# A change to a kernel

A Trainium2 kernel in Tile. Each change is traced through the code before it is run; then its result is given, and at the end why.

## The inputs

From the reference program:

~~~python
D_MODEL = 1024
BATCH = 1
SEQ = 128
DEPTH = 1
DEC_BATCH = 1
DEC_SEQ = 1024
PAST_LEN = 128
GRID_W = 64
D_RNN = 1024
N_LRU_HEADS = 4
LRU_HEAD_DIM = D_RNN // N_LRU_HEADS
LRU_C = 8.0
CONV_W = 4
CONV_LEFT = 2
CONV_RIGHT = 1
D_FNET = 512
N_FNET_GROUPS = 8
FNET_GROUP_DIM = D_FNET // N_FNET_GROUPS
N_IN = 2 * D_RNN + D_FNET + 2 * D_MODEL
D_FF = ((8 * D_MODEL + 3 * 256 - 1) // (3 * 256)) * 256
EPS = 1e-6
kernel_name = "hybrid_rglru_fnet_diffusion_step"
_drawn_inputs = setup_inputs
def setup_inputs(seed: int = 0) -> dict:
    key = jax.random.key(seed)
    ks = jax.random.split(key, 26)
    f32 = jnp.float32
    nrm = lambda k, s, sc: jax.random.normal(k, s, f32) * sc
    u = jax.random.uniform(ks[15], (DEPTH, 2, D_RNN), f32, minval=0.9, maxval=0.999)
    a0 = u ** (1.0 / LRU_C)
    lru_lambda = jnp.log(a0) - jnp.log1p(-a0)
    return {
        "x_prompt": nrm(ks[0], (BATCH, SEQ, D_MODEL), 1.0),
        "x_sample": nrm(ks[1], (DEC_BATCH, DEC_SEQ, D_MODEL), 1.0),
        "state_lru": nrm(ks[2], (DEC_BATCH, DEPTH, 2, D_RNN), 0.5),
        "c": nrm(ks[3], (DEC_BATCH, D_MODEL), 1.0),
        "c_ctx": nrm(ks[4], (D_MODEL,), 1.0),
        "norm1_g": 1.0 + nrm(ks[5], (DEPTH, D_MODEL), 0.02),
        "norm2_g": 1.0 + nrm(ks[6], (DEPTH, D_MODEL), 0.02),
        "ada_w": nrm(ks[7], (DEPTH, D_MODEL, 6 * D_MODEL), 0.02),
        "ada_b": nrm(ks[8], (DEPTH, 6 * D_MODEL), 0.02),
        "w_in": nrm(ks[9], (DEPTH, D_MODEL, N_IN), D_MODEL ** -0.5),
        "b_in": nrm(ks[10], (DEPTH, N_IN), 0.02),
        "conv_w": nrm(ks[11], (DEPTH, CONV_W, D_RNN), CONV_W ** -0.5),
        "conv_b": nrm(ks[12], (DEPTH, D_RNN), 0.02),
        "lru_wa": nrm(ks[13], (DEPTH, 2, N_LRU_HEADS, LRU_HEAD_DIM, LRU_HEAD_DIM), LRU_HEAD_DIM ** -0.5),
        "lru_ba": nrm(ks[14], (DEPTH, 2, D_RNN), 0.02),
        "lru_wx": nrm(ks[16], (DEPTH, 2, N_LRU_HEADS, LRU_HEAD_DIM, LRU_HEAD_DIM), LRU_HEAD_DIM ** -0.5),
        "lru_bx": nrm(ks[17], (DEPTH, 2, D_RNN), 0.02),
        "lru_lambda": lru_lambda,
        "w_lru_out": nrm(ks[18], (DEPTH, D_RNN, D_MODEL), D_RNN ** -0.5),
        "w_fnet_out": nrm(ks[19], (DEPTH, D_FNET, D_MODEL), D_FNET ** -0.5),
        "w_out": nrm(ks[20], (DEPTH, D_MODEL, D_MODEL), D_MODEL ** -0.5),
        "ffn_w_in": nrm(ks[21], (DEPTH, D_MODEL, 2 * D_FF), D_MODEL ** -0.5),
        "ffn_w_out": nrm(ks[22], (DEPTH, D_FF, D_MODEL), D_FF ** -0.5),
        "final_g": 1.0 + nrm(ks[23], (D_MODEL,), 0.02),
    }
def setup_inputs(seed=0):
    import zlib
    import numpy as np
    out = dict(_drawn_inputs(seed))
    spreads = {}
    factors = {'norm1_g': 4.608, 'norm2_g': 7.801, 'lru_ba': 8.0, 'lru_bx': 7.469, 'final_g': 2.907}
    for name, (base, spread) in spreads.items():
        noise = np.random.default_rng([zlib.crc32(name.encode()), seed]).standard_normal(out[name].shape)
        drawn = base * np.exp(spread * noise) if base else spread * noise
        out[name] = __import__('jax').numpy.asarray(drawn.astype(out[name].dtype))
    for name, factor in factors.items():
        out[name] = (out[name] * factor).astype(out[name].dtype)
    return out
~~~

## The kernel

This version passes the check below. Parts that the changes do not touch are left out, as marked.

~~~python
import math
import sys
from contextlib import ExitStack
import numpy as np
import concourse.bass as bass
import concourse.tile as tile
from concourse import mybir
from concourse._compat import with_exitstack
F32 = mybir.dt.float32
F32R = mybir.dt.float32r
AF = mybir.ActivationFunctionType
ALU = mybir.AluOpType
PSUM = bass.MemoryType.PSUM
DRAM = bass.MemoryType.DRAM
P = 128
D = 1024
KD = D // P
LAT = 1024
CTX = 128
T = LAT + CTX
CH = T // 3
H = T // 2
# ... lines 23 to 30 stand in the diff
EPS = 1e-6
NT = 33
MARGIN = 2.0
_VECS = [("n1g", 8), ("n2g", 8), ("fg", 8), ("b_in", 36), ("cw", 32), ("cb", 8), ("ba", 16), ("bx", 16),
         ("lam", 16), ("st", 16), ("ada_b", 48), ("c", 16)]
# ... lines 36 to 40 left out
    return ap.rearrange("p (c n) -> p c n", c=3)
class Step:
    def __init__(self, t, pe, post=None, pieces=(), pre=None, before=None, quiet=False):
        self.t, self.pe, self.post, self.pieces, self.pre, self.before = t, pe, post, list(pieces), pre, before
        self.quiet, self.after = quiet, None
# ... lines 46 to 52 stand in the diff
    lp = ctx.enter_context(tc.tile_pool(name="lp", bufs=4))
    tp = ctx.enter_context(tc.tile_pool(name="tp", bufs=NT))
    sm = ctx.enter_context(tc.tile_pool(name="sm", bufs=2))
    psa = ctx.enter_context(tc.tile_pool(name="psa", bufs=2, space=PSUM))
    dr = ctx.enter_context(tc.tile_pool(name="dr", bufs=1, space=DRAM))
    pools, open_pools = {}, {}
    def open_pool(key, *defs, **kw):
        for g in reversed(open_pools.pop(key, [])):
            g.__exit__(None, None, None)
        gs = [tc.tile_pool(name=n, bufs=b, reuse_waits="tile", **kw) for n, b in defs]
        for (n, _), g in zip(defs, gs):
            pools[n.rstrip("0123456789")] = g.__enter__()
        open_pools[key] = gs
    def close_pools():
        for key in list(open_pools):
            open_pool(key)
    scope = {"w": 0}
    def scope_w(n):
        scope["w"] = n
        open_pool("w", *([("wraw%d" % n, 4), ("who%d" % n, 5)] if n == 1 else [("wraw%d" % n, 3), ("whl%d" % n, 3)]))
# ... lines 73 to 75 left out
    held = []
# ... lines 77 to 79 left out
    def TT(name, dt=F32, shape=(P, T)):
        t = tp.tile(list(shape), dt, name=name, tag="T")
        held.append(t)
        return t
    def LL(name, shape=(P, T)):
        return lp.tile(list(shape), F32, name=name, tag="L")
    def Z(name="z"):
        return pools["psz"].tile([P, 3, 512], F32, name=name, tag="z")
    def G(name="g"):
        return pools["psg"].tile([P, 2, 512], F32, name=name, tag="g")
    def A(name="a"):
        return psa.tile([P, 512], F32, name=name, tag="a")
# ... lines 92 to 94 left out
    sgb_d = dr.tile([KD, P, T], F32, name="sgb_d")
    gbob_d = dr.tile([KD, P, T], F32, name="gbob_d")
# ... lines 97 to 116 left out
    def V(name, i=0, n=1):
# ... lines 118 to 140 left out
    pieces, scopes = [], []
    state = {"dma": 0, "prep": 0}
    raws, hls = {}, {}
    class Item:
        def __init__(self, dma, prep, scope):
            self.dma, self.prep, self.scope = dma, prep, scope
    def raw_tile():
        return pools["wraw"].tile([P, 1024], F32, name="wr", tag="wr")
    def piece_dma(i):
        src = pieces[i]
# ... lines 151 to 156 left out
    cost = {"A": 0.0, "D": 0.0}
    def piece_prep(i):
        if isinstance(pieces[i], Item):
            hls[i] = pieces[i].prep()
            return
        r = raws.pop(i)
        h = pools["whl"].tile([P, 2, 1024], F32R, name="hl", tag="hl")
        nc_a.copy(h[:, 0], r)
        nc_v.tensor_sub(h[:, 1], r, h[:, 0].bitcast(F32))
        hls[i] = h
        cost["A"] += 1.1
        cost["D"] += 1.25
    def advance(dma_to, prep_to):
        end = next((i for i in range(state["prep"], len(pieces)) if scopes[i] != scope["w"]), len(pieces))
        prep_to = min(prep_to, end)
        dma_to = min(dma_to, end)
        while state["prep"] < prep_to:
            if state["dma"] <= state["prep"]:
                piece_dma(state["dma"])
                state["dma"] += 1
            piece_prep(state["prep"])
            state["prep"] += 1
# ... lines 179 to 186 stand in the diff
            for i, (w, xx) in enumerate(passes):
                for c in range(3):
                    nc_t.matmul(ps[:, c, :CH], w, xx[:, c * CH:(c + 1) * CH],
                                start=(k == first and i == 0), stop=(k == last and i == 2))
    def split(src, hi, lo, eng=None):
        (eng or nc_v.tensor_copy)(hi, src)
        nc_v.tensor_sub(lo, src, hi.bitcast(F32))
    def token_tiles(lo, hi):
        out = []
        for a in range(lo, hi, P):
            n = min(P, hi - a)
            out.append((a + n - P, P - n, a, n))
        return out
    def stat_mean(acc, *spans):
        st = A("st")
        for t, (a, _, _, _) in enumerate(q for s in spans for q in token_tiles(*s)):
            nc_t.matmul(st[:, 2 * t:2 * t + 2], acc[:, a:a + P], omean[:], start=True, stop=True)
# ... lines 204 to 212 left out
    def stat_bcast(rr, dst, skip=None):
# ... lines 214 to 226 left out
        nc_v.tensor_tensor(na, nl, lam, op=ALU.min)
# ... lines 228 to 230 left out
        nc_v.tensor_scalar(e2, ey, 2.0, None, op0=ALU.add)
# ... lines 232 to 244 left out
        nc_v.tensor_scalar(pm, nl, 0.0, None, op0=ALU.max)
        nc_v.scalar_tensor_tensor(spp, ser, 2.0, pm, op0=ALU.mult, op1=ALU.add)
        nc_v.tensor_scalar(spn, spp, -8.0, None, op0=ALU.mult)
        nc_v.tensor_scalar(spp, spp, 8.0, None, op0=ALU.mult)
    hhi, hlo = [None] * KD, [None] * KD
    def ada_split(q):
        hl = []
# ... lines 252 to 261 left out
        ps = A("adaps")
# ... lines 263 to 304 left out
    bg = []
    def drain(n=0):
        while len(bg) > n:
            bg.pop(0)[0]()
    def zpost_sigmoid_spill(dst, bi):
        def post(ps, m):
            s = TT("sg")
            nc_a.activation(v3(s[:]), ps[:, :, :CH], AF.Sigmoid, bias=V("b_in", bi + m))
            nc_p.dma_start(dst[m], s[:])
            cost["A"] += 1.3
        return post
    def zstep(piece, post, m, hi=None, lo=None, free=False):
        box = {}
        def pe(hl):
            ps = Z()
            box["ps"] = ps
            mm3(ps, hl[0], lambda k: k, range(KD), hi or hhi, lo or hlo, 0, KD - 1)
            if free:
                (hi or hhi).clear()
                (lo or hlo).clear()
# ... lines 325 to 366 left out
    def xr_post(ps, b):
# ... lines 368 to 370 left out
        bias = V("b_in", b)
# ... lines 372 to 375 left out
        cw = [V("cw", 8 * k + b) for k in range(4)]
# ... lines 377 to 389 left out
    def gate_steps(b):
        box = {}
        steps = []
        hd = b // 2
        for g in range(4):
            def pe(hl, g=g):
                ps = Z()
                box["ps"] = ps
                if g == 0:
                    box["hl"] = hl[0]
                mm3(ps, box["hl"], lambda k, g=g: 2 * g + k - 2 * hd, (2 * hd, 2 * hd + 1), xchi, xclo,
                    2 * hd, 2 * hd + 1)
            def post(g=g):
                t = TT(f"g{b}_{g}")
                d = g // 2
                nc_a.activation(v3(t[:]), box["ps"][:, :, :CH], AF.Sigmoid,
                                bias=V("ba" if g % 2 == 0 else "bx", 8 * d + b))
                box["g", g] = t
                cost["A"] += 1.3
                if g == 3:
                    bg.extend(lru_tasks(b, box))
                    if b % 2 == 1:
                        for q in (b - 1, b):
                            del xchi[q], xclo[q]
            steps.append(Step(2.95, pe, post, [gatew[b // 2, b % 2]] if g == 0 else [], quiet=g < 3))
        return steps
    def lru_tasks(b, box):
# ... lines 417 to 437 left out
        def f_scan(d):
# ... lines 439 to 444 left out
            else:
# ... lines 446 to 449 left out
                nc_v.tensor_tensor_scan(rv(sq[d], LAT, T), rv(a[d], LAT, T), rv(r[d], LAT, T), 0.0,
                                        op0=ALU.mult, op1=ALU.add)
                nc_v.tensor_copy(stt[:, 8 + b:9 + b], sq[d][:, LAT:LAT + 1])
        def f_rec():
            nc_v.tensor_add(sq[0], sq[0], sq[1])
        def f_p():
            nc_v.tensor_mul(sq[0], sq[0], e["gel"])
            nc_p.dma_start(p_d[b], sq[0][:])
            del xc[b]
            for q in (a, sq, r, gi):
                q.clear()
            box.clear()
            e.clear()
        seq = [(f_load, 0, 0)]
        for f, ca, cd in ((f_exp, 1.35, 0), (f_tanh, 1.35, 0), (f_ix, 0, 1.35), (f_sq, 0, 0.7), (f_m2, 0, 1.35),
                          (f_sqrt, 1.3, 0), (f_scan, 0, 3.1)):
            for d in range(2):
                seq.append(((lambda f=f, d=d: f(d)), ca, cd))
        seq.append((f_rec, 0, 1.35))
        seq.append((f_p, 0, 1.35))
        return seq
# ... lines 471 to 489 stand in the diff
                    rh = hl_k[:, 0, (k % 4) * 256:(k % 4) * 256 + 256]
                    rl = hl_k[:, 1, (k % 4) * 256:(k % 4) * 256 + 256]
                    th, tl = hhi[k][:, t * P:(t + 1) * P], hlo[k][:, t * P:(t + 1) * P]
                    nc_t.matmul(ps, th, rh, start=(k == 0), stop=False)
                    nc_t.matmul(ps, th, rl, start=False, stop=False)
                    nc_t.matmul(ps, tl, rh, start=False, stop=(k == KD - 1))
# ... lines 496 to 502 stand in the diff
                nc_v.tensor_add(xs[t // 4][:, t % 4:t % 4 + n, :], z, bias.to_broadcast([P, n, 256]))
            cost["D"] += 3.5
# ... lines 505 to 633 stand in the diff
            t = LL("pl")
            nc_s.dma_start(t[:], p_d[k])
            lbox["p", k] = t
        def g(k):
            if k + 1 < KD:
# ... lines 639 to 646 stand in the diff
        q = lbox.pop(("gbob", m))
        nc_v.tensor_mul(v3(s[:]), ps[:, :, :CH], v3(s[:]))
        nc_v.tensor_add(s, s, q)
        for h in range(2):
            sc = s[:, h * H:(h + 1) * H]
            t = mx[h][m] = TT("mx", F32R, (P, 2, H))
            nc_a.copy(t[:, 0], sc)
            nc_v.tensor_sub(t[:, 1], sc, t[:, 0].bitcast(F32))
        cost["D"] += 4.2
        cost["A"] += 1.4
    x2 = [None] * KD
    acc2 = {}
    def resid(dst, ps, gq, m, src, lo, hi):
        e = min(hi, LAT)
        nc_v.scalar_tensor_tensor(dst[:, lo:e], ps[:, :e - lo], mods[:, gq, 0, m:m + 1], src[:, lo:e],
                                  op0=ALU.mult, op1=ALU.add)
        if e < hi:
            nc_v.scalar_tensor_tensor(dst[:, e:hi], ps[:, e - lo:hi - lo], mods[:, gq, 1, m:m + 1], src[:, e:hi],
                                      op0=ALU.mult, op1=ALU.add)
# ... lines 666 to 669 left out
    def accum_sq(m, lo, hi, add, new=None):
# ... lines 671 to 679 left out
    def mm_half(ps, w, ks, xs, first=True, last=True):
# ... lines 681 to 688 left out
    def wo_step(m, half):
        box = {}
        lo = half * H
        def pe(hl):
            if half == 0:
                w = hl[0]
                if m >= 5:
                    lbox["wo", m] = w
            else:
                w = lbox.pop(("wo", m)) if m >= 5 else hl[0]
            ps = box["ps"] = G()
            mm_half(ps, lambda e, k: w[:, e, k * P:(k + 1) * P], range(KD), lambda k: (mx[half][k][:, 0], mx[half][k][:, 1]))
            if m == (4 if half else KD - 1):
                mx[half][:] = [None] * KD
                if half:
                    scope_w(1)
        def post():
            src = lbox.pop(("x", m, half))
# ... lines 707 to 721 left out
        def pre():
# ... lines 723 to 732 left out
    def norm2_bcast(half):
# ... lines 734 to 739 left out
        dst, skip = [], []
# ... lines 741 to 754 left out
        def f(k):
            norm2_scale(k, 0)
            t = bop[k] = TT("b1", F32R, (P, 2, H))
            o = x2[k][:, :H]
            nc_a.activation(t[:, 0], o, AF.Identity, bias=mods[:, 1, 0, k:k + 1])
            nc_v.scalar_tensor_tensor(t[:, 1], o, mods[:, 1, 0, k:k + 1], t[:, 0].bitcast(F32), op0=ALU.add,
                                      op1=ALU.subtract)
            norm2_shift(k, 0)
        return [((lambda k=k: f(k)), 1.6, 1.6) for k in (1, 5, 2, 6, 3, 7, 0, 4)]
    def norm2_tasks1():
        def f(q):
            for k in (q, q + 4):
                norm2_scale(k, 1)
                norm2_shift(k, 1)
            b12, b2 = x2[q][:, H:], x2[q + 4][:, H:]
            t = b22[q] = TT("b22", F32R, (P, 2, H))
            nc_a.copy(t[:, 0], b2)
            nc_v.tensor_sub(x2[q][:, :H], b12, x2[q][:, :H])
            nc_v.tensor_sub(b12, b2, b12)
            nc_v.tensor_sub(t[:, 1], b2, t[:, 0].bitcast(F32))
        def g(q):
            b2 = x2[q + 4][:, H:]
            nc_v.tensor_sub(b2, b2, x2[q][:, :H])
            nc_v.tensor_sub(x2[q + 4][:, :H], x2[q + 4][:, :H], b2)
            for k in (q, q + 4):
                thi[k] = TT("thi", F32R, (P, 2, H))
                tlo[k] = TT("tlo", F32R, (P, 2, H))
                split(two(x2[k][:]), thi[k], tlo[k][:], nc_a.copy)
                x2[k] = None
# ... lines 784 to 788 left out
        def f(k):
            if name == "B11":
                return bop[k][:, 0], bop[k][:, 1]
            if name == "B21":
                return bop[k + 4][:, 0], bop[k + 4][:, 1]
            if name == "B22":
                return b22[k][:, 0], b22[k][:, 1]
            q, c = {"T1": (k, 0), "T3": (k, 1), "T4": (k + 4, 0), "T2": (k + 4, 1)}[name]
            return thi[q][:, c], tlo[q][:, c]
# ... lines 798 to 803 left out
    def unit_items(j, rest):
# ... lines 805 to 812 left out
        def parts(src):
# ... lines 814 to 843 left out
        tail = [Item(no, lambda: parts(un.x[:, 512:]), 1), Item(no, lambda: parts(un.x[:, 0:512]), 1),
                Item(no, lambda: parts(un.a2[:, 512:]), 1), Item(no, s4_, 1)]
        return s2 + tail if rest else head + s2 + a12 + tail
    def unit_steps(j, rest=None, W=None):
# ... lines 848 to 851 left out
            def pe(hl):
                if first:
                    setattr(un, grp, G())
                w = hl[0]
                mm_half(getattr(un, grp), lambda e, k: w[:, e, k * P:(k + 1) * P], range(4), x_of(x), first)
# ... lines 857 to 868 left out
            nc_v.tensor_add(two(un.w1[:, 0:H]), ps("be"), two(un.w1[:, 0:H]))
# ... lines 870 to 897 left out
        for n, item in zip(order, items):
            grp, x, first, post = todo[n]
# ... lines 900 to 913 left out
    def fo_step(gi, m):
# ... lines 915 to 917 left out
        box = {}
        def pe(hl):
            ps = Z()
            box["ps"] = ps
            if m % per == 0:
                fbox["w"] = hl[0]
            mm3(ps, fbox["w"], lambda j: (m % per) * n + j - js[0], js, shi, slo, js[0], js[-1])
        def post():
            resid2(x2[m], box["ps"], 3, m, x2[m])
            resid(x2[m], box["ps"][:, 2, :], 3, m, x2[m], 768, T)
            cost["D"] += 1.6
            nxt = GRPS[gi + 1]
            if m % 2 == 0 and m // 2 < len(nxt):
                s_load(nxt[m // 2])
            if m % 2 == 1 and m // 2 < len(nxt):
                s_split(nxt[m // 2])
            if m == KD - 1:
                for j in js:
                    del shi[j], slo[j]
        def pre():
# ... lines 938 to 940 left out
        return Step(1.47 * n, pe, post, [w_ff[gi - 1, m // 2] if n == 4 else w_ff2[m // 4]] if m % per == 0 else [],
                    pre=pre)
    SPANS = ((640, T), (0, CH), (CH, 640))
    def last_step(si, ms):
        lo, hi = SPANS[si]
        js = GRPS[-1]
        box = {}
# ... lines 948 to 969 left out
        def post():
            for b, m in enumerate(ms):
                resid(x2[m], box["ps"][:, b, :], 3, m, x2[m], lo, hi)
            for m in ms:
                accum_sq(m, lo, hi, nc_v.tensor_add if (si == 2 and m > 5) or (si == 1 and m > 5) else nc_p.tensor_add, TT)
        return Step(0.0, pe, post, [w_ff[len(GRPS) - 2, q] for q in range(3)] if si == 0 and ms[0] == 0 else [])
    def final_bcast(si):
        lo, hi = SPANS[si]
        a = A("bc")
        nb["bc"] = a
        stat_bcast(nb["rr"], [a[:, t * P:(t + 1) * P] for t in range((hi - lo) // P)])
    def final_out(si, groups=((0,), (1,), (2,), (3,), (4,), (5,), (6,), (7,)), bc=None):
        lo, hi = SPANS[si]
        bc = nb["bc"] if bc is None else bc
        for ks in groups:
            t = TT("yt", shape=(P, len(ks), hi - lo))
            for i, k in enumerate(ks):
                nc_v.scalar_tensor_tensor(t[:, i], x2[k][:, lo:hi], V("fg", k), bc[:, :hi - lo], op0=ALU.mult,
                                          op1=ALU.mult)
            nc_s.dma_start(y_out[ks[0]:ks[-1] + 1, :, lo:hi].rearrange("k p n -> p k n"), t[:])
    steps = []
    for m in range(KD):
        steps.append(zstep(w_in[8 + m], yr_post, m))
    gbp = zpost_sigmoid_spill(sgb_d, 28)
    gap = zpost_sigmoid_spill(sga_d, 20)
# ... lines 995 to 1001 stand in the diff
        steps.append(g())
# ... lines 1003 to 1020 stand in the diff
    wo1[6].cap, wo1[7].cap = 1, 0
    steps += wo1
    wo2 = [wo_step(m, 1) for m in (7, 6, 5, 0, 1, 2, 3, 4)]
    wo2[0].cap, wo2[1].cap = 0, 1
    wo2[1].before = lambda: norm2_sum(0)
    p1 = wo2[1].pe
    wo2[1].pe = lambda hl: (p1(hl), norm2_bcast(0))
    wo2[2].before = lambda: (bg.extend(norm2_tasks0()), drain(7))
    for q, n in ((3, 5), (4, 4), (5, 3), (6, 2), (7, 0)):
        wo2[q].before = lambda n=n: drain(n)
    for q in wo2:
        q.quiet = True
    steps += wo2
    pu = [unit_steps(j, None, (lambda: TT("w1")) if j > 1 else (lambda: LL("w1"))) for j in range(NPRE)]
    order = [(0, 1), (1, 1), (0, 2), (1, 2), (2, 1), (3, 1), (2, 2), (4, 1), (3, 2), (5, 1), (4, 2), (5, 2)]
    pre_items = {}
    for i, (j, n) in enumerate(order):
# ... lines 1038 to 1046 left out
        elif i < 10:
            st.before = lambda n=9 - i: drain(n)
        steps.append(st)
    steps[-1].before = drain
# ... lines 1051 to 1073 left out
    for gi, js in enumerate(GRPS):
        if gi + 1 < len(GRPS):
            for m in range(KD):
                steps.append(fo_step(gi, m))
            if gi == 0:
                steps[-KD].before = lambda: open_pool("z", ("psz2", 2), space=PSUM)
            continue
        for si in range(3):
            ss = [last_step(si, ms) for ms in ((0, 1, 2), (3, 4, 5), (6, 7))]
            if si == 0:
                ss[0].before = acc2.clear
            elif si == 1:
                ss[1].before = lambda: nb.update(rr=stat_sum(acc2["a"], *SPANS[0]))
                q1 = ss[1].pe
                ss[1].pe = lambda hl, p1=q1: (p1(hl), final_bcast(0))
                ss[2].before = lambda: final_out(0)
            else:
                q1 = ss[1].pe
                ss[1].pe = lambda hl, p1=q1: (p1(hl), final_bcast(1))
                ss[2].before = lambda: final_out(1, [(0, 1), (2, 3)])
            steps += ss
    ends = []
    for s in steps:
        pieces.extend(s.pieces)
# ... lines 1098 to 1105 stand in the diff
    x_load(0, 1)
    zz = [None] * 4
    accs = {}
    def square(k):
        if k == 0:
            accs["a"] = LL("acc")
            nc_a.activation(accs["a"], x[0], AF.Square)
        else:
            sq = LL("sq")
            nc_a.activation(sq, x[k], AF.Square)
            (nc_p if k < 6 else nc_v).tensor_add(accs["a"], accs["a"], sq)
    def bias_row(q0):
        ps = A("bw")
        for q in (q0, q0 + 1):
            n = 0
            for k in range(KD):
                for i in range(2):
                    nc_t.matmul(ps[:4, (q - q0) * P:(q - q0 + 1) * P], b4[:, k, :], hls[q][:, i, k * P:(k + 1) * P],
# ... lines 1124 to 1145 left out
    ps = ada_mm(ada_split(1))
# ... lines 1147 to 1189 left out
    for k in range(KD):
# ... lines 1191 to 1195 left out
        if k == 3:
            row = bias_row(2)
            zc.append(TT("zc"))
            nc_v.tensor_mul(v3(zc[2][:]), zz[2][:, :, :CH], v3(bct[:]))
            del hls[2]
# ... lines 1201 to 1204 left out
    zc.append(TT("zc"))
    nc_v.tensor_mul(v3(zc[3][:]), zz[3][:, :, :CH], v3(bct[:]))
    for q in range(2):
        nc_v.tensor_mul(zc[q], zc[q], bct)
    for q in range(4):
# ... lines 1210 to 1215 stand in the diff
    tP = 0.0
    cost["A"] = cost["D"] = 10.0
    for i in range(4, len(steps)):
        s = steps[i]
        if i + 1 < len(steps) and steps[i + 1].pre is not None and not getattr(steps[i + 1], "pd", False):
            steps[i + 1].pd = True
            steps[i + 1].pre()
        prep_to = ends[i] + s.cap
        advance(prep_to + (5 if scope["w"] == 1 else 2), prep_to)
        if s.before is not None:
            s.before()
        hl = [hls[q] for q in range(ends[i] - len(s.pieces), ends[i])]
        s.pe(hl)
        for q in list(hls):
            if q < ends[i]:
                del hls[q]
        del hl
        cost["A"] = max(cost["A"], tP)
        cost["D"] = max(cost["D"], tP)
# ... lines 1235 to 1244 left out
        if s.after is not None:
            s.after()
        steps[i] = None
    nc_p.dma_start(st_out, stt[:])
# ... lines 1249 to 1256 left out
def _dft(n):
    j = np.arange(n)
    th = 2.0 * np.pi * ((j[:, None] * j[None, :]) % n) / n
    return np.cos(th), -np.sin(th)
def _consts():
    c16, s16 = _dft(16)
    c64, s64 = _dft(64)
# ... lines 1264 to 1274 stand in the diff
def _cols(v):
    v = np.asarray(v).reshape(-1, P)
    return v.T
def kernel(**inputs):
    import concourse.bacc as _bacc
# ... lines 1280 to 1282 left out
    g = {k: np.asarray(v) for k, v in inputs.items()}
    xs = np.concatenate([g["x_sample"][0], g["x_prompt"][0]], axis=0)
    xT = xs.T.reshape(KD, P, T)
    c2 = np.stack([g["c"][0], g["c_ctx"]], axis=0)
    vecs = np.concatenate([
# ... lines 1288 to 1290 left out
        c2.reshape(2, KD, P).transpose(2, 1, 0).reshape(P, 16)], axis=1)
    aw = g["ada_w"][0]
    ada1 = aw[:, :2048].reshape(4, 2, P, 2, 4, 256).transpose(4, 0, 2, 1, 3, 5).reshape(4, 4, P, 2, 512)
    ada2 = aw.T.reshape(6, 8, P, D)
    w_in = g["w_in"][0]
    w_xf = w_in[:, 2048:2560].reshape(2, 4, P, 2, 256).transpose(3, 0, 2, 1, 4).reshape(2, 2, P, 1024)
# ... lines 1297 to 1311 stand in the diff
    nc = _bacc.Bacc("TRN2", target_bir_lowering=False, num_devices=1)
    arrays, args = {}, []
    for name, a in arrs.items():
        a = np.ascontiguousarray(a)
        arrays[f"in_{name}_dram"] = a
        args.append(nc.dram_tensor(f"in_{name}_dram", a.shape, _mybir.dt.from_np(a.dtype), kind="ExternalInput").ap())
    for i, shape in enumerate([(KD, P, T), (P, 16)]):
        args.append(nc.dram_tensor(f"out_{i}_dram", shape, F32, kind="ExternalOutput").ap())
# ... lines 1320 to 1322 left out
    yT = r.results[0]["out_0_dram"].reshape(D, T)
    y = np.ascontiguousarray(yT.T)
    st = r.results[0]["out_1_dram"].reshape(P, 2, KD).transpose(1, 2, 0).reshape(1, 1, 2, D)
    return (y[LAT:].reshape(1, CTX, D), y[:LAT].reshape(1, LAT, D), np.ascontiguousarray(st))
~~~

## The check

Each version is built for the chip and then run in the instruction-level simulator with its race detector on. The run must end, and the outputs must be finite and agree with the reference within bounds. A version can fail by a data race, a semaphore race, a deadlock, NaN or inf, wrong values, a read of memory that it has not written, or a refusal by the build. The simulator fills memory that was never written with NaN and refuses most reads of bytes that still belong to an earlier tile. Tile gives a tile its slot at its first write; tiles of one tag take their slots in the order in which the code first writes them, while other ready work may be reordered; a deadlock over slots is found when the kernel is built.

## Change 1, to the kernel above

~~~diff
--- before.py
+++ after.py
@@ -23,8 +23,9 @@
 HC = H // 2
 NPRE = 6
 NW = 33
-ND = 16 * NW
-NF = ND + CTX
+NC = 34
+C2 = 2 * NC
+NF = 8 * NW + NC
 FF = 2816
 NJ = FF // P
 GRPS = [[0, 1]] + [list(range(s, s + 4)) for s in range(2, NJ, 4)]
@@ -46,7 +47,7 @@
         self.cap = 3 - max(1, len(self.pieces))
 @with_exitstack
 def kernel_body(ctx: ExitStack, tc: tile.TileContext, xT, vecs, cbc, bfb, ada1, ada2, w_in, w_xf, gatew,
-                         w_lru, w_fnet, w_out, w_uv, w_ff, w_ff2, dftc, dftx, identd, y_out, st_out):
+                         w_lru, w_fnet, w_fnq, w_out, w_uv, w_ff, w_ff2, dftc, dftx, identd, y_out, st_out):
     nc = tc.nc
     nc_v, nc_a, nc_p, nc_t, nc_s = nc.vector, nc.scalar, nc.gpsimd, nc.tensor, nc.sync
     cst = ctx.enter_context(tc.tile_pool(name="cst", bufs=1))
@@ -179,8 +180,13 @@
         while state["dma"] < dma_to:
             piece_dma(state["dma"])
             state["dma"] += 1
+    woven = []
+    def weave():
+        for f in woven.pop(0) if woven else ():
+            f()
     def mm3(ps, hl, wk, ks, xhi, xlo, first, last):
         for k in ks:
+            weave()
             whi = hl[:, 0, wk(k) * P:(wk(k) + 1) * P]
             wlo = hl[:, 1, wk(k) * P:(wk(k) + 1) * P]
             passes = ((whi, xhi[k]), (whi, xlo[k]), (wlo, xhi[k]))
@@ -471,19 +477,23 @@
     fx = {}
     F = {}
     fhi, flo = [None] * 4, [None] * 4
+    nyq = {}
     def xf_before():
         drain()
-        fx["dc"] = TT("dc", shape=(P, 900))
+        fx["dc"] = TT("dc", shape=(P, 836))
         nc_s.dma_start(fx["dc"][:], dftc)
-        fx["dx"] = TT("dx", shape=(P, 768))
-        nc_s.dma_start(fx["dx"][:, :256], dftx)
-        nc_s.dma_start(fx["dx"][:, 256:], bfb[0:1, :].to_broadcast([P, 512]))
+        fx["dx"] = TT("dx", shape=(P, 968))
+        nc_s.dma_start(fx["dx"][:, :456], dftx)
+        nc_s.dma_start(fx["dx"][:, 456:], bfb[0:1, :].to_broadcast([P, 512]))
+        fx["uc"] = TT("uc", shape=(P, 4, 2 * C2))
+        fx["vb"] = TT("vb", shape=(P, 2, 4, P))
     def xf_step(hf):
         box = {}
         def pe(hl):
             zs = [Z(), Z()]
             box["zs"] = zs
             for t in range(9):
+                weave()
                 ps = zs[t // 6][:, (t % 6) // 2, (t % 2) * 256:(t % 2) * 256 + 256]
                 for k in range(KD):
                     hl_k = hl[k // 4]
@@ -496,7 +506,7 @@
         def post():
             xs = [TT(f"X{hf}{q}", shape=(P, 4, 256)) for q in range(3)]
             fx["X", hf] = xs
-            bias = fx["dx"][:, None, 256 + 256 * hf:512 + 256 * hf]
+            bias = fx["dx"][:, None, 456 + 256 * hf:712 + 256 * hf]
             for t in range(0, 9, 2):
                 n = 2 if t < 8 else 1
                 z = box["zs"][t // 6][:, (t % 6) // 2, :n * 256].rearrange("p (a b) -> p a b", a=n)
@@ -505,129 +515,211 @@
             box.clear()
         return Step(23.5, pe, post, [w_xf[hf, 0], w_xf[hf, 1]], before=xf_before if hf == 0 else None)
     def dft_a(ct):
-        def pe(hl):
+        c0 = (ct % 2) * P
+        def part(q):
             X = fx["X", ct // 2]
-            c0 = (ct % 2) * P
-            u = TT("u", shape=(P, 2, NW, 16))
-            uv = u.rearrange("p c w r -> p c r w")
-            for q in range(4):
-                ps = A()
-                for e in range(2):
-                    i = 2 * q + e
-                    nc_t.matmul(ps[:, e * 4 * NW:(e + 1) * 4 * NW], X[i // 4][:, i % 4, c0:c0 + P],
-                                fx["dc"][:, 0:4 * NW], start=True, stop=True)
-                pv = ps[:, :8 * NW].rearrange("p (e c r w) -> p c e r w", e=2, c=2, r=2)
-                for c in range(2):
-                    o = uv[:, c, 4 * q:4 * q + 4, :].rearrange("p (e r) w -> p e r w", e=2)
-                    (nc_v.tensor_copy if c else nc_a.copy)(o, pv[:, c])
-            fx["U", ct] = u
-            uc = TT("uc", shape=(P, 256))
+            if q == 0:
+                fx["U", ct] = TT("u", shape=(P, 2, NW, 16))
+            uv = fx["U", ct].rearrange("p c w r -> p c r w")
             ps = A()
-            nc_t.matmul(ps[:, :256], X[2][:, 0, c0:c0 + P], fx["dx"][:, 0:256], start=True, stop=True)
-            nc_v.tensor_copy(uc, ps[:, :256])
-            fx["Uc", ct] = uc
+            for e in range(2):
+                i = 2 * q + e
+                nc_t.matmul(ps[:, e * 4 * NW:(e + 1) * 4 * NW], X[i // 4][:, i % 4, c0:c0 + P],
+                            fx["dc"][:, 0:4 * NW], start=True, stop=True)
+            pv = ps[:, :8 * NW].rearrange("p (e c r w) -> p c e r w", e=2, c=2, r=2)
+            for c in range(2):
+                o = uv[:, c, 4 * q:4 * q + 4, :].rearrange("p (e r) w -> p e r w", e=2)
+                (nc_v.tensor_copy if c else nc_a.copy)(o, pv[:, c])
+            cost["A"] += 0.5
+            cost["D"] += 0.5
+        def ctx_part():
+            X = fx["X", ct // 2]
+            ps = A()
+            nc_t.matmul(ps[:, :2 * C2], X[2][:, 0, c0:c0 + P], fx["dx"][:, 0:2 * C2], start=True, stop=True)
+            nc_v.tensor_copy(fx["uc"][:, ct, :], ps[:, :2 * C2])
             if ct % 2 == 1:
                 del fx["X", ct // 2]
-            cost["A"] += 2.0
-            cost["D"] += 2.4
-        return Step(2.6, pe)
+            cost["D"] += 0.4
+        return [lambda q=q: part(q) for q in range(4)] + [ctx_part]
     def dft_b(ct):
-        def pe(hl):
-            u = fx.pop(("U", ct)).rearrange("p c w r -> p c (w r)")
-            va = TT("va", shape=(P, 4, 256))
-            vb = TT("vb", shape=(P, 256))
+        def part(q):
+            pair, o = ct // 2, ct % 2
+            u = fx["U", ct].rearrange("p c w r -> p c (w r)")
             dc = fx["dc"]
-            for q in range(3):
-                ps = A()
-                n = 2 if q < 2 else 1
-                m = P if q < 2 else 16
-                for e in range(n):
-                    j = 2 * q + e
-                    o = ps[:m, e * 256:(e + 1) * 256]
-                    nc_t.matmul(o, u[:, 0, P * j:P * j + m], dc[:, 132:388], start=True, stop=False)
-                    nc_t.matmul(o, u[:, 1, P * j:P * j + m], dc[:, 388:644], start=False, stop=True)
-                if q < 2:
-                    (nc_a.copy if q else nc_v.tensor_copy)(va[:, 2 * q:2 * q + 2, :],
-                                                           ps[:].rearrange("p (e n) -> p e n", e=2))
-                else:
-                    nc_v.tensor_copy(vb[:m, :], ps[:m, :256])
-            fx["V", ct] = (va, vb)
-            cost["A"] += 0.7
-            cost["D"] += 1.1
-        return Step(4.3, pe)
-    def dft_c(ct):
-        def pe(hl):
-            va, vb = fx.pop(("V", ct))
-            uc = fx.pop(("Uc", ct))
-            f = TT(f"F{ct}", shape=(P, NF))
-            F[ct] = f
+            if o == 0 and q < 2:
+                fx["va", pair, q] = TT("va", shape=(P, 2, 4, P))
+            n = 2 if q < 2 else 1
+            m = P if q < 2 else 16
+            dst = fx["va", pair, q] if q < 2 else fx["vb"][:, pair:pair + 1]
+            ps = A()
+            pv = ps.rearrange("p (e i n) -> p e i n", e=2, i=2)
+            for e in range(n):
+                j = 2 * q + e
+                for i in range(2):
+                    nc_t.matmul(pv[:m, e, i, :], u[:, i, P * j:P * j + m], dc[:, 132 + i * P:132 + (i + 1) * P],
+                                start=True, stop=True)
+            nc_a.copy(dst[:m, :, 0:2, o * 64:o * 64 + 64], pv[:m, :n, :, 0:64])
+            nc_v.tensor_copy(dst[:m, :, 2:4, o * 62:o * 62 + 62], pv[:m, :n, :, 64:126])
+            for i in range(2):
+                nc_v.tensor_copy(dst[:m, :, 3 - i, 124 + 2 * o:126 + 2 * o], pv[:m, :n, i, 126:128])
+            if q == 2:
+                del fx["U", ct]
+            cost["A"] += 0.5
+            cost["D"] += 0.9
+        return [lambda q=q: part(q) for q in range(3)]
+    def dft_c(pair, odd):
+        def grid_part():
+            f = F[pair, odd] = LL("F", (P, 2, NF))
             dc = fx["dc"]
-            fr = f[:, :ND].rearrange("p (r w) -> p r w", w=NW)
+            re, im = (3, 2) if odd else (0, 1)
             ps = A()
             for e in range(4):
+                va = fx["va", pair, e // 2]
                 o = ps[:, e * P:(e + 1) * P]
-                nc_t.matmul(o, va[:, e, 0:P], dc[:, 644:772], start=True, stop=False)
-                nc_t.matmul(o, va[:, e, P:256], dc[:, 772:900], start=False, stop=True)
-            nc_a.copy(fr[:, :, 0:32].rearrange("p r (j w) -> p j r w", j=4),
-                      ps[:].rearrange("p (j r w) -> p j r w", j=4, w=8))
+                nc_t.matmul(o, va[:, e % 2, re, :], dc[:, 580:708], start=True, stop=False)
+                nc_t.matmul(o, va[:, e % 2, im, :], dc[:, 708:836], start=False, stop=True)
+            pv = ps[:].rearrange("p (j h r w) -> p h j r w", j=4, h=2, w=8)
+            for h in range(2):
+                (nc_v.tensor_copy if h else nc_a.copy)(
+                    f[:, h, :8 * NW].rearrange("p (r w) -> p r w", w=NW)[:, :, 0:32].rearrange(
+                        "p r (j w) -> p j r w", j=4), pv[:, h])
+            cost["A"] += 0.5
+            cost["D"] += 0.5
+        def rest_part():
+            f = F.pop((pair, odd))
+            dc, dx, vb, uc = fx["dc"], fx["dx"], fx["vb"], fx["uc"]
+            re, im = (3, 2) if odd else (0, 1)
             ps = A()
             o = ps[:, :16]
-            nc_t.matmul(o, vb[:16, 0:P], dc[:16, 644:772:8], start=True, stop=False)
-            nc_t.matmul(o, vb[:16, P:256], dc[:16, 772:900:8], start=False, stop=True)
-            o = ps[:, 64:192]
-            nc_t.matmul(o, dc[:, 132:260], uc[:, 0:P], start=True, stop=False)
-            nc_t.matmul(o, dc[:, 388:516], uc[:, P:256], start=False, stop=True)
-            nc_v.tensor_copy(fr[:, :, 32:33], ps[:, :16].rearrange("p (r w) -> p r w", w=1))
-            nc_v.tensor_copy(f[:, ND:NF], ps[:, 64:192])
-            cost["A"] += 0.7
-            cost["D"] += 0.7
-        return Step(2.6, pe)
-    def f_split():
-        fx.clear()
-        for ct in range(4):
-            fhi[ct] = TT(f"fhi{ct}", F32R, (P, NF))
-            flo[ct] = TT(f"flo{ct}", F32R, (P, NF))
-            split(F.pop(ct), fhi[ct], flo[ct], nc_a.copy)
-        cost["A"] += 4.4
-        cost["D"] += 5.2
+            nc_t.matmul(o, vb[:16, pair, re, :], dc[:16, 580:708:8], start=True, stop=False)
+            nc_t.matmul(o, vb[:16, pair, im, :], dc[:16, 708:836:8], start=False, stop=True)
+            o = ps[:, 64:64 + C2]
+            if odd:
+                seq = [(dx[:, 136 + 62 * (1 - t):264 + 62 * (1 - t)], uc[:, 2 * pair + t, C2:]) for t in range(2)]
+                seq += [(dx[:, 326 + 2 * (1 - t):454 + 2 * (1 - t)], uc[:, 2 * pair + t, :C2]) for t in range(2)]
+            else:
+                seq = [(dc[:, 388 + 64 * (1 - t):516 + 64 * (1 - t)], uc[:, 2 * pair + t, :C2]) for t in range(2)]
+            for i, (w, xx) in enumerate(seq):
+                nc_t.matmul(o, w, xx, start=(i == 0), stop=(i == len(seq) - 1))
+            for h in range(2):
+                nc_v.tensor_copy(f[:, h, :8 * NW].rearrange("p (r w) -> p r w", w=NW)[:, :, 32:33],
+                                 ps[:, 8 * h:8 * h + 8].rearrange("p (r w) -> p r w", w=1))
+            nc_v.tensor_copy(f[:, :, 8 * NW:], ps[:, 64:64 + C2].rearrange("p (h n) -> p h n", h=2))
+            if odd:
+                for r in (0, 32, 64):
+                    nc_s.dma_start(nyq["f"][r + 4 * pair:r + 4 * pair + 4], f[124:128])
+            i = 2 * pair + odd
+            fhi[i] = TT(f"fhi{i}", F32R, (P, 2, NF))
+            flo[i] = TT(f"flo{i}", F32R, (P, 2, NF))
+            split(f, fhi[i], flo[i], nc_a.copy)
+            if odd:
+                for q in range(2):
+                    del fx["va", pair, q]
+                if pair == 1:
+                    fx.clear()
+                    x_, r = nyq["x"], nyq.pop("f")
+                    nc_a.copy(x_[:72], r[:72])
+                    nc_v.tensor_sub(x_[32:40], r[32:40], x_[32:40].bitcast(F32))
+            cost["A"] += 1.0
+            cost["D"] += 1.5
+        return [grid_part, rest_part]
+    def nyq_before():
+        nyq["x"] = TT("nqx", F32R, (P, 2, NF))
+        nyq["f"] = TT("nqf", F32, (P, 2, NF))
+        nc_p.memset(nyq["f"][:72], 0.0)
+        r = LL("nqr", (P, 1024))
+        nc_p.memset(r[:72], 0.0)
+        for o in (0, 32, 64):
+            nc_s.dma_start(r[o:o + 8], w_fnq)
+        w = nyq["w"] = TT("nqw", F32R, (P, 1024))
+        nc_a.copy(w[:72], r[:72])
+        nc_v.tensor_sub(w[64:72], r[64:72], w[64:72].bitcast(F32))
+        cost["A"] += 1.1
+        cost["D"] += 1.2
     lbox = {}
-    def load_l(key, src):
-        t = LL("ld")
+    def load_l(key, src, new=None):
+        t = (new or LL)("ld")
         nc_s.dma_start(t[:], src)
         lbox[key] = t
-    def ob_step(m):
+    ob_op = {}
+    def ob_item(m):
         box = {}
-        def pe(hl):
-            ps = Z()
-            box["ps"] = ps
-            for k in range(4):
-                w = [[hl[0][:, e, (4 * r + k) * P:(4 * r + k + 1) * P] for e in range(2)] for r in range(2)]
-                parts = [(0, 0, lambda f: f[:, 0:10 * NW], 10 * NW), (0, 1, lambda f: f[:, 10 * NW:], NF - 10 * NW),
-                         (1, 2, lambda f: f[:, :ND].rearrange("p (r w) -> p r w", w=NW)[:, :, 1:NW], 512)]
-                for r, c, cols, n in parts:
-                    for i, (we, x_) in enumerate(((0, fhi), (0, flo), (1, fhi))):
-                        nc_t.matmul(ps[:, c, :n], w[r][we], cols(x_[k]),
-                                    start=(k == 0 and i == 0), stop=(k == 3 and i == 2))
-        def post():
-            g = TT("gbob")
-            s = lbox.pop(("sgb", m))
+        def dma():
+            box["r"] = raw_tile()
+            nc_s.dma_start(box["r"][:], w_fnet[m])
+        def prep():
+            if m % 2 == 0:
+                ob_op[m // 2] = pools["whl"].tile([P, 2, 1024], F32R, name="hl", tag="hl")
+            h, r = ob_op[m // 2], box.pop("r")
+            s = LL("fe", (P, 512))
+            nc_v.tensor_add(s[:, 0:256], r[:, 0:256], r[:, 256:512])
+            nc_v.tensor_sub(s[:, 256:512], r[:, 512:768], r[:, 768:1024])
+            o = slice((m % 2) * 512, (m % 2) * 512 + 512)
+            nc_a.copy(h[:, 0, o], s)
+            nc_v.tensor_sub(h[:, 1, o], s, h[:, 0, o].bitcast(F32))
+            cost["A"] += 0.6
+            cost["D"] += 1.6
+            return h
+        return Item(dma, prep, 0)
+    def ob_steps(m):
+        box = {}
+        def part(odd, hl):
+            w = ob_op[m // 2]
             ps = box["ps"]
-            grid = lambda t: t[:, :LAT].rearrange("p (r w) -> p r w", w=64)
-            g3, s3 = grid(g), grid(s)
-            nc_v.tensor_mul(g3[:, 0:10, 0:NW], ps[:, 0, :10 * NW].rearrange("p (r w) -> p r w", w=NW),
-                            s3[:, 0:10, 0:NW])
-            nc_v.tensor_mul(g3[:, 10:16, 0:NW], ps[:, 1, :6 * NW].rearrange("p (r w) -> p r w", w=NW),
-                            s3[:, 10:16, 0:NW])
-            nc_v.tensor_mul(g[:, LAT:], ps[:, 1, 6 * NW:6 * NW + CTX], s[:, LAT:])
-            pv = ps[:, 2, :].rearrange("p (r w) -> p r w", w=32)[:, :, :31]
-            nc_v.tensor_mul(g3[:, 15:0:-1, 63:32:-1], pv[:, 1:16, :], s3[:, 15:0:-1, 63:32:-1])
-            nc_v.tensor_mul(g3[:, 0:1, 63:32:-1], pv[:, 0:1, :], s3[:, 0:1, 63:32:-1])
-            nc_p.dma_start(gbob_d[m], g[:])
-            cost["D"] += 2.2
+            for k in range(2):
+                for i, (we, x_) in enumerate(((0, fhi), (0, flo), (1, fhi))):
+                    o = (m % 2) * 512 + odd * 256 + k * P
+                    for c in range(2):
+                        nc_t.matmul(ps[:, c, :NF], w[:, we, o:o + P], x_[2 * k + odd][:, c, :],
+                                    start=(not odd and k == 0 and i == 0), stop=(odd == 1 and k == 1 and i == 2),
+                                    skip_group_check=odd == 1)
+        def pe_e(hl):
+            box["ps"] = G()
+            part(0, hl)
+            for c in range(2):
+                nc_t.matmul(box["ps"][:, c, :NF], nyq["w"][:72, m * P:(m + 1) * P], nyq["x"][:72, c, :], start=False,
+                            stop=True)
+        def post_e():
+            box["e"] = TT("eb", shape=(P, 2, NF))
+            nc_a.copy(box["e"], box["ps"][:, :2, :NF])
+            cost["A"] += 0.8
+        def pe_o(hl):
+            part(1, hl)
+            if m % 2 == 1:
+                del ob_op[m // 2]
             if m == KD - 1:
                 fhi.clear()
                 flo.clear()
-        return Step(5.9, pe, post, [w_fnet[m]], pre=lambda: load_l(("sgb", m), sgb_d[m]))
+                nyq.clear()
+        def post_o():
+            g = TT("gbob")
+            s = lbox.pop(("sgb", m))
+            ps, eb = box["ps"], box["e"]
+            half = lambda t: t[:, :LAT].rearrange("p (h r w) -> p h r w", h=2, w=64)
+            rows = lambda t: t[:, :2, :8 * NW].rearrange("p h (r w) -> p h r w", w=NW)
+            ctx_ = lambda t: t[:, :2, 8 * NW:NF]
+            n = LAT + C2
+            d = TT("df", shape=(P, 16 * NW + C2))
+            nc_v.scalar_tensor_tensor(d[:, :16 * NW].rearrange("p (h n) -> p h n", h=2), eb[:, :, :8 * NW], 2.0,
+                                      ps[:, :2, :8 * NW], op0=ALU.mult, op1=ALU.subtract)
+            nc_v.scalar_tensor_tensor(d[:, 16 * NW:].rearrange("p (h n) -> p h n", h=2), ctx_(eb), 2.0, ctx_(ps),
+                                      op0=ALU.mult, op1=ALU.subtract)
+            for h in range(2):
+                nc_v.tensor_mul(half(g)[:, h, :, 0:NW], rows(ps)[:, h], half(s)[:, h, :, 0:NW])
+            nc_v.tensor_mul(g[:, LAT:n].rearrange("p (h n) -> p h n", h=2), ctx_(ps),
+                            s[:, LAT:n].rearrange("p (h n) -> p h n", h=2))
+            dv = d[:, :16 * NW].rearrange("p (r w) -> p r w", w=NW)[:, :, 1:32]
+            grid = lambda t: t[:, :LAT].rearrange("p (r w) -> p r w", w=64)
+            g3, s3 = grid(g), grid(s)
+            nc_v.tensor_mul(g3[:, 15:0:-1, 63:32:-1], dv[:, 1:16, :], s3[:, 15:0:-1, 63:32:-1])
+            nc_v.tensor_mul(g3[:, 0:1, 63:32:-1], dv[:, 0:1, :], s3[:, 0:1, 63:32:-1])
+            k = CTX - C2
+            nc_v.tensor_mul(g[:, n:][:, ::-1], d[:, 16 * NW + 1:16 * NW + 1 + k], s[:, n:][:, ::-1])
+            nc_p.dma_start(gbob_d[m], g[:])
+            cost["D"] += 3.2
+            box.clear()
+        return (Step(1.95, pe_e, post_e, [ob_item(m), ob_item(m + 1)] if m % 2 == 0 else []),
+                Step(1.65, pe_o, post_o, pre=lambda: load_l(("sgb", m), sgb_d[m], TT)))
     phi, plo = [None] * KD, [None] * KD
     def p_tasks():
         def f(k):
@@ -639,8 +731,8 @@
                 f(k + 1)
             phi[k] = TT(f"phi{k}", F32R)
             plo[k] = TT(f"plo{k}", F32R)
-            split(lbox.pop(("p", k)), phi[k], plo[k])
-        return [((lambda: f(0)), 0, 0)] + [((lambda k=k: g(k)), 0, 2.1) for k in range(KD)]
+            split(lbox.pop(("p", k)), phi[k], plo[k], nc_a.copy)
+        return [((lambda: f(0)), 0, 0)] + [((lambda k=k: g(k)), 1.2, 1.4) for k in range(KD)]
     mx = [[None] * KD, [None] * KD]
     def oa_post(ps, m):
         s = lbox.pop(("sga", m))
@@ -995,7 +1087,7 @@
     gs = [zstep(w_in[28 + m], gbp, m) for m in range(KD)] + [zstep(w_in[20 + m], gap, m, free=m == KD - 1) for m in range(KD)]
     def g():
         return gs.pop(0)
-    steps += [g() for _ in range(4)]
+    steps += [g() for _ in range(3)]
     for hd in range(4):
         steps.append(zstep(w_in[2 * hd], xr_post, 2 * hd))
         steps.append(zstep(w_in[2 * hd + 1], xr_post, 2 * hd + 1))
@@ -1003,18 +1095,35 @@
         steps.extend(gate_steps(2 * hd))
         steps.append(g())
         steps.extend(gate_steps(2 * hd + 1))
-    steps += [xf_step(0), g(), dft_a(0), xf_step(1), dft_b(0), dft_a(1), g(), dft_c(0), dft_b(1), dft_a(2), g(), dft_c(1), dft_b(2), dft_a(3), dft_c(2), dft_b(3), dft_c(3)]
-    gs[0].before = f_split
-    steps += gs
-    ob = [ob_step(m) for m in range(KD)]
-    ob[0].before = lambda: bg.extend(p_tasks())
-    steps += ob
+    xf0, xf1 = xf_step(0), xf_step(1)
+    da = [dft_a(ct) for ct in range(4)]
+    db = [dft_b(ct) for ct in range(4)]
+    dc = [[dft_c(pair, odd) for odd in range(2)] for pair in range(2)]
+    one = lambda fs: [[f] for f in fs]
+    steps += [xf0, g(), xf1]
+    xf1.before = lambda: woven.extend(one(da[0] + da[1][:4]))
+    tail = gs[:]
+    gs.clear()
+    tail[0].before = lambda: woven.extend([[da[1][4], db[0][0]]] + one(db[0][1:] + db[1] + da[2][:2]))
+    tail[1].before = lambda: (nyq_before(), woven.extend(one(da[2][2:4]) + [[da[2][4], da[3][0]]] + one(da[3][1:4])
+                                                         + [[da[3][4], dc[0][0][0]], [dc[0][0][1]]]))
+    tail[2].before = lambda: woven.extend(one(dc[0][1] + db[2] + db[3]))
+    tail[3].before = lambda: woven.extend(one(dc[1][0] + dc[1][1]))
+    steps += tail
+    ob = [ob_steps(m) for m in range(KD)]
+    ob[0][0].before = lambda: (open_pool("z", ("psg0", 3), space=PSUM), bg.extend(p_tasks()))
+    for m in range(KD):
+        ob[m][0].cap = 2
+    steps.append(ob[0][0])
+    for m in range(1, KD):
+        steps += [ob[m][0], ob[m - 1][1]]
+    steps.append(ob[-1][1])
     oa = []
     for m in range(KD):
         s = zstep(w_lru[m], oa_post, m, phi, plo, m == KD - 1)
         s.pre = lambda m=m: (load_l(("sga", m), sga_d[m]), load_l(("gbob", m), gbob_d[m]))
         oa.append(s)
-    oa[0].before = drain
+    oa[0].before = lambda: (drain(), open_pool("z", ("psz1", 2), space=PSUM))
     steps += oa
     wo1 = [wo_step(m, 0) for m in range(KD)]
     wo1[0].before = lambda: open_pool("z", ("psg1", 3), space=PSUM)
@@ -1098,8 +1207,8 @@
         ends.append(len(pieces))
     past = False
     for q in pieces:
-        past = past or isinstance(q, Item)
-        scopes.append(1 if isinstance(q, Item) else 2 if past else 0)
+        past = past or isinstance(q, Item) and q.scope == 1
+        scopes.append(q.scope if isinstance(q, Item) else 2 if past else 0)
     advance(2, 0)
     nc_v.tensor_add(sel, ident[:4, 0:2], ident[:4, 2:4])
     ada_load(1)
@@ -1210,6 +1319,7 @@
         block_out(q, zc[q])
     zc.clear()
     zz.clear()
+    accs.clear()
     del hls[3], bct, rr, st, row
     bg.append((softplus, 0, 5.0))
     bg.extend(ada_tasks())
@@ -1264,11 +1374,13 @@
     c128, s128 = _dft(128)
     i2 = np.eye(2)
     a = [np.kron(i2, c64[:, :NW]), np.kron(i2, s64[:, :NW])]
-    cc, sc = np.kron(i2, c64), np.kron(i2, s64)
+    even, odd, nyq = np.kron(i2, c64[:, :32]), np.kron(i2, s64[:, 1:32]), np.kron(i2, c64[:, 32:33])
+    z = lambda n: np.zeros((P, n))
     cw, sw = [np.einsum("wv,rs->wrsv", np.eye(8), m).reshape(P, P) / 256.0 for m in (c16, -s16)]
-    dftc = np.concatenate(a + [cc, sc, -sc, cc, cw, sw], axis=1).astype(np.float32)
-    dftx = (np.concatenate([c128, s128], axis=1) / math.sqrt(128 * 64)).astype(np.float32)
-    return dftc, dftx, np.eye(P, dtype=np.float32)
+    dftc = np.concatenate(a + [even, odd, nyq, even, -odd, nyq, z(64), even, z(64), cw, sw], axis=1)
+    r = math.sqrt(128 * 64)
+    dftx = np.concatenate([c128[:, :C2] / r, s128[:, :C2] / r, z(62), -odd, z(66), z(126), nyq, z(2)], axis=1)
+    return dftc.astype(np.float32), dftx.astype(np.float32), np.eye(P, dtype=np.float32)
 def _blocks(w):
     k, n = w.shape
     return w.reshape(k // P, P, n // P, P).transpose(2, 1, 0, 3).reshape(n // P, P, k)
@@ -1297,15 +1409,21 @@
     w4 = np.stack([g["lru_wa"][0, 0], g["lru_wx"][0, 0], g["lru_wa"][0, 1], g["lru_wx"][0, 1]])
     gatew = w4.reshape(4, 4, 2, P, 2, P).transpose(1, 4, 3, 0, 2, 5).reshape(4, 2, P, 1024)
     wn = g["w_fnet_out"][0]
-    mirror = np.array([64 * q + (-r) % 64 for q in range(8) for r in range(64)])
-    w_fnet = np.concatenate([_blocks(wn), _blocks(wn[mirror])], axis=2)
+    rows = lambda f, q, n: np.concatenate([f(64 * g) for g in range(4 * q, 4 * q + 4)] + [np.zeros((n, D), wn.dtype)])
+    zero = np.zeros((1, D), wn.dtype)
+    parts = [[rows(lambda o: wn[o:o + 32], q, 0) for q in range(2)],
+             [rows(lambda o: np.concatenate([zero, wn[o + 63:o + 32:-1]]), q, 0) for q in range(2)],
+             [rows(lambda o: wn[o + 1:o + 32], q, 4) for q in range(2)],
+             [rows(lambda o: wn[o + 63:o + 32:-1], q, 4) for q in range(2)]]
+    w_fnet = np.concatenate([_blocks(np.concatenate(p)) for p in parts], axis=2)
+    w_fnq = wn[32::64]
     wf = g["ffn_w_out"][0]
     w_ff = wf[256:].reshape(5, 4, P, 4, 2, P).transpose(0, 3, 2, 4, 1, 5).reshape(5, 4, P, 1024)
     w_ff2 = wf[:256].reshape(2, P, 2, 4, P).transpose(2, 1, 3, 0, 4).reshape(2, P, 1024)
     dftc, dftx, ident = _consts()
     arrs = {
         "xT": xT, "vecs": vecs, "cbc": c2, "bfb": g["b_in"][0][2048:2560].reshape(1, 512), "ada1": ada1, "ada2": ada2,
-        "w_in": _blocks(w_in), "w_xf": w_xf, "gatew": gatew, "w_lru": _blocks(g["w_lru_out"][0]), "w_fnet": w_fnet,
+        "w_in": _blocks(w_in), "w_xf": w_xf, "gatew": gatew, "w_lru": _blocks(g["w_lru_out"][0]), "w_fnet": w_fnet, "w_fnq": w_fnq,
         "w_out": _blocks(g["w_out"][0]), "w_uv": _blocks(g["ffn_w_in"][0]), "w_ff": w_ff, "w_ff2": w_ff2,
         "dftc": dftc, "dftx": dftx, "ident": ident,
     }
~~~

### Trace

1. The diff in order.
- Constants: `NC = 34`, `C2 = 68`, `NF = 8*33+34 = 298`.
- Signature: `w_fnq` is added after `w_fnet`.
- `mm3` and `xf_step`: `weave()` runs one queued list per k or t.
- `xf_before`: `dc` 836 wide, `dx` 968 wide, new `uc` and `vb` on tag T.
- `dft_a/b/c`: now lists of closures on the A banks; `F` moves to tag L.
- `nyq_before`: `nqx`, `nqf`, `nqw` (T) and `nqr` (L).
- `ob_item`, `ob_steps`: folded weights in tag hl, PSUM from `G()`, `eb` and `df` on T.
- `p_tasks`: the hi copy goes to ScalarE.
- Step list: 3 leading g's, `woven` fills, pools `psg0` and `psz1`.
- Scopes by `q.scope`; `accs.clear()`; host tables and weights.

2. Does the step list run out of g's? There are 16. Three lead, each of four heads takes two (8), and `[xf0, g(), xf1]` takes one, making 12. `tail` therefore has exactly 4, the indices used, and the last is the `free` one.

3. Are all closures consumed in order?
- xf1: `da[0] + da[1][:4]` is 5+4 = 9 lists, and t makes 9 trips.
- tail[0]: 1 + 2 + 3 + 2 = 8 for 8 values of k.
- tail[1]: 2 + 1 + 3 + 2 = 8.
- tail[2]: 2 + 3 + 3 = 8.
- tail[3]: 4 of 8, then nothing.

Every X, u or va is written before it is used: `da[2]` first reads X1 in tail[0], after xf1's step. `del fx["va", 0, q]` runs in `dc[0][1]`'s rest part, after both of that pair's grid parts. The lines that call `post` are left out; the passing sequence also used X after `xf_step`, with one `g()` step between for half 0.

4. Table offsets. `dc`: 132 for `a`, even 132:196, odd 196:258, nyq 258:260, even 260:324, -odd 324:386, nyq 386:388, zeros 388:452, even 452:516, zeros 516:580, cw 580:708, sw 708:836. `dx`: 136 for cos and sin, zeros to 198, -odd to 260, zeros to 326 and on to 452, nyq 452:454, zeros to 456. For t=0 the odd window is 198:326, giving 62 columns then zeros; for t=1 it is 136:264, giving columns 62..123. The nyq windows 328:456 and 326:454 put it at 124..125 and 126..127. Even windows 452:580 and 388:516 also fit.

5. Are real and imaginary parts right? The full product is re = u0·c − u1·s, im = u0·s + u1·c. The even part takes u0·c (index 0) and u1·c (index 1). The odd part takes −u1·s at index 3 and u0·s at index 2, and `re, im = (3, 2)`. Nyquist goes to `3 - i`: u0·c at 3, u1·c at 2. This agrees.

6. Is any column of `va` or `vb` unwritten? Indices 0:2 get 0:64 and 64:128. Indices 2:4 get 0:62, 62:124 and then 124:126, 126:128. All 128 columns are covered once both halves run. `vb` is written and read only on 16 partitions. `u` gets r = 4q..4q+3 for q = 0..3, all 16. No NaN enters.

7. Mirror algebra. For real input, Re F(−r,−w,f) = Re F(r,w,−f), which is E − O. `ps` ends as E+O and `eb` holds E with Nyquist, so 2·eb − ps = E − O. Host rows: `wn[o:o+32]` plus `[zero, 63..33]` for even, and 1..31 minus 63..33 with 4 zero rows for odd. The zero rows cancel the Nyquist values on partitions 124..127. Context: `n = 1092`, 60 elements from frequencies 1..60, reversed into 127..68. Frequencies 0..67 are written directly. No gap.

8. Nyquist operand. Rows 0..7 hold hi·hi, rows 32..39 x-lo with w-hi, rows 64..71 x-hi with w-lo. Both sources are memset to zero on 72 partitions before the DMAs, so rows between groups are finite. Pair p fills 4p..4p+3 of each group, matching `wn[32::64]`. The subtractions start at partition 32 or 64 on both inputs, so the quadrants match and the Trainium skill's VectorE two-input hazard is absent. The final copy follows the last DMA into `nqf` through tracked dependencies.

9. PSUM bits. In `pe_e` only the first matmul per bank has start; Nyquist closes with stop. ScalarE reads E, then `pe_o` adds with start False. Could another group clear those bits in between? Per the Trainium skill's PSUM page, bits are cleared by a `first_mm` matmul in that bank and quadrants; a synchronised mid-group read is allowed. Each G tile has its own two banks, and steps for m+1 use another tile. The add therefore lands on E. `skip_group_check` is an argument of the builder not otherwise shown; it is aimed at exactly this reopening.

10. PSUM space. `psg0` has 3 tiles × 2 banks = 6, plus `psa` 2 = 8. Live at once: m and m+1, then m cleared; three slots suffice. `psz1` with 2×3 banks returns before oa. No VectorE instruction has two PSUM inputs: `eb` is SBUF. 298 columns fit one bank.

11. Slots of tag T (33), at the tightest place, tail[3]'s last closure: hhi/hlo 16, dc/dx/uc/vb 4, nq 3, va 2, fhi/flo 8, that is 33. A sigmoid tile waiting on its spill DMA may delay one slot, but that spill depends on nothing later. Could it deadlock? hhi frees after PE work that needs no fhi, so no cycle. In ob: 8 + 2 + phi/plo 16 + two eb + sgb + gbob + df = 31.

12. Slots of tag hl (3). At ob[6][0], `cap = 2` prepares oa's first two pieces while pairs 2 and 3 are live: four tiles. The fourth waits for pair 2, last read in ob[5][1]. Does ob[5][1]'s PE work need that fourth tile? It needs `fhi`, pair 2, and the ScalarE read of E for m=5, traced earlier. Nothing there waits for oa's weights, so ready PE work proceeds and frees the slot. Earlier, ob[2][0] holds pairs 0, 1, 2: exactly three. No cycle.

13. Slots of tag L (4): F one at a time, nqr short, fe short. At `drain()` before oa[0], two `pl` plus sga and gbob give 4. The raw tiles for items are popped in `prep`, and their DMA branch is in lines left out.

14. Operand legality: access patterns keep at most four dims, DMA source `f[124:128]` is 4×2×298 on both sides, GpSimd touches only SBUF. Host shapes: four parts of `(8, 128, 256)` concatenate to 1024, matching `raw_tile`; `w_fnq` is 8×1024 and its argument order matches `arrs`.

15. Weighing: no fault follows from the printed lines. The riskiest access is the reopened accumulation in `pe_o` over banks that ScalarE has read, closed by `start=(not odd and k == 0 and i == 0)` with each m on its own G tile. What remains is slot pressure in tags T and hl. The forecast is a pass.

Verdict before the run: it passes the check (chance of passing: 83 in 100).

### Result

The version deadlocked.

~~~text
DeadlockException: Deadlock detected!
Tile pl_5679 (needed by I-5680, InstDMACopy from kernel.py::727) is waiting for a slot of tag 'L' of pool 'lp' (bufs=4); all of that tag's slots are held by ld_5643, ld_5645, ld_5670, ld_5672.
If the tiles on a line above must be live at the same time, raise bufs= for their tag or give some of them another tag.
  line 1438, in kernel: with _tile.TileContext(nc) as tc:
~~~

## Trying a fix

The message says that `pl_5679`, a tile of `p_tasks`, waits in tag L while four `ld` tiles hold all four slots. The `ob` loads now use `TT`, so these are `sga` and `gbob` of `oa[0]` and `oa[1]`. In the main loop `steps[i + 1].pre()` runs before `s.before()`: at `oa[0]` the loads for `oa[1]` are traced, and only then `drain`. The `ld` tiles are freed by `oa_post`, whose PE work needs every `phi`, and so every `pl`: a cycle. Change 1 books 3.2 + 1.6 of `cost["D"]` per m against 3.6 of PE time in `ob_steps`, so `bg` likely no longer empties during `ob`. Step 13 counted only one `oa` pair at that drain. A repair must finish `p_tasks` before the second pair loads. Draining at `ob[-1][0]` precedes even the first pair, without a larger pool.

~~~diff
--- before.py
+++ after.py
@@ -1115,4 +1115,5 @@
     for m in range(KD):
         ob[m][0].cap = 2
+    ob[-1][0].before = drain
     steps.append(ob[0][0])
     for m in range(1, KD):
~~~

At `ob[-1][0]` no `oa` load is traced yet, so tag L needs only two `pl` tiles at a time, and the later `ld` tiles find four slots free. The new pressure is on tag T: 16 `phi` and `plo`, 8 `fhi` and `flo`, `nqx` and `nqw`, plus up to seven `eb`, `sgb`, `gbob` and `df` tiles make 33, the limit. A value fault or another slot wait hidden behind this one remains possible, yet a pass is more likely. Chance of passing: 76 in 100.

The patched version passed the check.

The run confirms that emptying `bg` before any `oa` load is traced removes the slot cycle; the patched version was not run on a chip. It does not show how many tasks were left, since that was a guess at left-out lines. The patch cures the fault and gives up spreading leftover tasks over the last `ob` steps. "must finish `p_tasks`" is too strong: the `pl` tiles have only to be written first. `ob[-1][1].before` would likely serve too.

## Why change 1 failed

The rule is that tiles of one tag are first written in code order, so a `pl` traced after four `ld` tiles cannot take a slot ahead of them, even though their release depends on it.

What protected these lines before was likely slack: eight ob steps of 5.9 gave 47.2, against a VectorE cost of 8*(2.2+1.25+2.1) = 44.4. With the change the PE time is 28.8 in all, against 8*(3.2+1.6+1.4) = 49.6.

On a chip. The build stops while the instructions are being ordered, so no program exists and nothing reaches a chip.

The trace in hindsight. Step 13 took for its count the tiles at `drain()` without placing that call in the main loop, where the `pre` of the following step comes first.

The step also did not ask what each holder waits for, as step 12 did for tag hl. How many tasks would remain at that drain was never asked. The printed costs pointed to more than before: steps of 1.95 and 1.65 instead of 5.9, `cost["D"]` 3.2 instead of 2.2, and `prep` adding 1.6 per m. Step 1 noted the `p_tasks` change, but no step compared the budgets. Step 15 then named only tags T and hl for slot pressure and left L out. In the patched version tag T, at the limit in the forecast's count, did not block.

To carry over. When a change shortens the steps that absorb background tasks, recount how many remain at the next `drain()`. At that point list the tiles of each shared tag in first-write order, including those from the next step's `pre`, with what releases each.
